# A change to a kernel

A Trainium2 kernel in raw Bass. Each change is traced through the code before it is run; then its result is given, and at the end why.

## The inputs

From the reference program:

~~~python
D_MODEL = 1024
BATCH = 1
SEQ = 512
DEPTH = 2
CHUNK = 64
Q_BLOCK = 128
N_A_LAYERS = DEPTH // 2
N_B_LAYERS = DEPTH - N_A_LAYERS
A_HEADS = 8
A_HEAD_DIM = D_MODEL // (2 * A_HEADS)
B_HEADS = 16
B_HEAD_DIM = D_MODEL // B_HEADS
LEFT_CHUNKS = 8
BAND_CHUNKS = LEFT_CHUNKS + 1
MAX_REL_DIST = 256
D_FF = -(-8 * D_MODEL // (3 * 256)) * 256
ROPE_THETA = 10000.0
LN_EPS = 1e-5
SUBLN_EPS = 1e-5
DEEPNORM_ALPHA = (2 * DEPTH) ** 0.25
DEEPNORM_BETA = (8 * DEPTH) ** -0.25
N_META = 16
EPS = 1e-6
HG_HEADS = 4
HG_DIM = 128
HG_WIDTH = HG_HEADS * HG_DIM
RET_HEADS = 4
RET_DK = 32
RET_DV = 64
RET_QK_WIDTH = RET_HEADS * RET_DK
RET_V_WIDTH = RET_HEADS * RET_DV
ROPE_BASE = 10000.0
LRU_WIDTH = 256
LRU_BLOCKS = 4
LRU_BLOCK = LRU_WIDTH // LRU_BLOCKS
LRU_CONV = 4
LRU_C = 8.0
D_MIX = HG_WIDTH + RET_V_WIDTH + LRU_WIDTH
IN_COLS = sum(IN_SIZES)
IN_SPLITS = tuple(int(s) for s in np.cumsum(IN_SIZES)[:-1])
D_FF_2 = 2816
FFN_CONV = 3
_drawn_inputs = setup_inputs
def setup_inputs(seed=0):
    out = dict(first_inputs(seed))
    for name, value in second_inputs(seed + 1).items():
        if name != "x":
            out[name + "_2"] = value
    return out
def setup_inputs(seed=0):
    import zlib
    import numpy as np
    out = dict(_drawn_inputs(seed))
    spreads = {}
    factors = {'a_subln_g': 4.776,
     'b_rel_bias': 4.545,
     'hg_lb_logits_2': 8.0,
     'hg_norm_g_2': 4.875,
     'ret_norm_g_2': 6.869,
     'lru_gate_a_b_2': 64.0,
     'lru_gate_i_b_2': 33.25,
     'norm_ffn_g_2': 2.955,
     'ffn_conv_b_2': 5.587,
     'final_norm_g_2': 8.014,
     'lru_conv_b_2': 5.985}
    for name, (base, spread) in spreads.items():
        noise = np.random.default_rng([zlib.crc32(name.encode()), seed]).standard_normal(out[name].shape)
        drawn = base * np.exp(spread * noise) if base else spread * noise
        out[name] = __import__('jax').numpy.asarray(drawn.astype(out[name].dtype))
    for name, factor in factors.items():
        out[name] = (out[name] * factor).astype(out[name].dtype)
    return out
~~~

## The kernel

This version passes the check below. Parts that the changes do not touch are left out, as marked.

~~~python
import math
from contextlib import ExitStack
import numpy as np
import concourse.bass as bass
from concourse import mybir
D = 1024
T = 528
META = 16
FF = 2816
NF = FF // 128
ALPHA = 4.0 ** 0.25
RAW = 3
# ... lines 13 to 51 left out
        w = f"m_in{l}"
        widest(w, 1024)
        for h in range(4):
            for c in (1536, 0, 512):
                cols(w, c + 128 * h)
        cols(w, 2816)
        cols(w, 2944)
        wide(w, 2304)
        for c in (2560, 2048, 2176, 3072, 3200, 2688):
            cols(w, c)
        for m in range(8):
            cols(f"m_out{l}", 128 * m)
        ffn(f"g_in{l}", f"g_out{l}")
    return plan
def param_columns():
    at, n = {}, 0
    for name, k in (("ln_g", 32), ("ln_b", 32), ("subln", 1), ("lam", 256), ("nmix", 16), ("nffn", 16),
                    ("nfin", 8), ("lb", 8), ("hgn", 2), ("retn", 2), ("lcw", 16), ("lcb", 4), ("gab", 4),
                    ("gib", 4), ("lru", 4), ("fcw", 264), ("fcb", 88)):
        at[name] = n
        n += k
# ... lines 73 to 81 stand in the diff
            yield from flatten(x)
    elif w is not None:
# ... lines 84 to 98 stand in the diff
def build(nc, wts, xT, mT, pp, cst, cstm, tA, tR, dt_h, biasT, gates, out):
    F = mybir.dt.float32
    R = mybir.dt.float32r
    U8 = mybir.dt.uint8
    ALU = mybir.AluOpType
    ACT = mybir.ActivationFunctionType
    AX = mybir.AxisListType
    plan = unit_plan()
    pc, npp = param_columns()
    pe, act, dve, pool, sp = (Queue(n) for n in ("pe", "act", "dve", "pool", "sp"))
    ctx = ExitStack()
    with ctx:
        def sb(name, shape, dt=F, c=ctx):
            return c.enter_context(nc.sbuf_tensor(name, shape, dt))
        X = sb("X", [128, 8, T])
        XH = sb("XH", [128, 8, T], R)
        XL = sb("XL", [128, 8, T], R)
        raw = sb("raw", [128, RAW, 2048])
        WH = sb("WH", [128, NS, 1024], R)
        WL = sb("WL", [128, NS, 1024], R)
        PP = sb("PP", [128, npp])
        C = sb("C", [128, CN])
        rstd = sb("rstd", [128, T])
        small = sb("small", [128, 64])
        lbvs = [sb(f"lbv{l}", [128, 32]) for l in range(2)]
        P = ctx.enter_context(nc.psum_tensor("P", [128, 4096], F))
        sems = {n: ctx.enter_context(nc.semaphore("s_" + n)) for n in ("pe", "act", "dve", "pool")}
        raw_sem = [ctx.enter_context(nc.semaphore(f"s_raw{i}")) for i in range(RAW)]
        out_sem = ctx.enter_context(nc.semaphore("s_out"))
        nload = [0]
        issue = {"sp": nc.sync.dma_start, "act": nc.scalar.dma_start, "pool": nc.gpsimd.dma_start}
# ... lines 130 to 136 stand in the diff
        ones_mean = C[:, CM:CM + 128]
        ones_head = C[:, CG:CG + 128]
        ones_ret = C[:, CB:CB + 128]
        perm_a = C[:, CPA:CPA + 128]
        perm_r = C[:, CPR:CPR + 128]
        mask_uv = sb("mask_uv", [1, 192], mybir.dt.bfloat16)
        mask_u = mask_uv[:, 0:128]
        mask_v = mask_uv[:, 128:192]
        eps5 = C[:, CE:CE + 1]
        eps6 = C[:, CE + 1:CE + 2]
        def par(name, i, n=1):
            return PP[:, pc[name] + i:pc[name] + i + n]
        ld_x = [load(act, X[:, k, META:T], xT[:, k, :]) for k in range(8)]
        ld_c = load(pool, C[:, :], cst)
        ld_p = load(pool, PP[:, :], pp)
        ld_m = load(pool, X[:, :, 0:META], mT)
        bank_free = [[] for _ in range(8)]
        mask_ready = [pool(do(nc.gpsimd.memset, mask_uv[:, 0:64], 1.0)),
                      pool(do(nc.gpsimd.memset, mask_uv[:, 64:128], 0.0)),
                      pool(do(nc.gpsimd.memset, mask_uv[:, 128:192], NEG))]
# ... lines 157 to 164 left out
        def release(banks, *toks):
            for b in banks:
                bank_free[b] = list(toks)
# ... lines 168 to 174 left out
        def load_chunks(upto):
            while st["load"] <= upto and 2 * st["load"] < len(plan):
# ... lines 177 to 179 left out
                t = sp(do(nc.sync.dma_start, raw[:, s, 0:n], wts[c, :, 0:n]),
                       raw_done.get(c - RAW))
                t.sem, t.val = raw_sem[s], 16 * (c // RAW + 1)
                raw_tok[c] = t
                st["load"] += 1
        def convert(u):
            c, s = u // 2, u % NS
            load_chunks(c)
            a = length(u - 1) if u % 2 else 0
            n = length(u)
            src = raw[:, c % RAW, a:a + n]
            th = act(do(nc.scalar.activation, WH[:, s, 0:n], src, ACT.Copy), raw_tok[c], pe_done.get(u - NS))
            if st["share"] and u % 2:
                tl = pool(do(nc.gpsimd.tensor_tensor, WL[:, s, 0:n], src, WH[:, s, 0:n].bitcast(F), ALU.subtract), th)
            else:
                tl = dve(do(nc.vector.tensor_tensor, WL[:, s, 0:n], src, WH[:, s, 0:n].bitcast(F), ALU.subtract), th)
            conv[u] = [th, tl]
            raw_done.setdefault(c, []).append(tl)
        def need(u):
            while st["conv"] <= u:
                convert(st["conv"])
                st["conv"] += 1
        def run_ahead():
            while st["conv"] < min(len(plan), st["cur"] + NS):
# ... lines 204 to 217 stand in the diff
        def until(condition):
            while not condition():
                step()
        class Lanes:
# ... lines 222 to 228 stand in the diff
                        yield from self.tasks[n].pop(0)
                        self.done[n] += 1
                    else:
                        yield
            def wait(self, pairs):
                until(lambda: min(self.done) >= pairs)
            def finish(self):
# ... lines 236 to 249 stand in the diff
            kt = 0
            total = sum(plan[u][2] for u in units)
            for u in units:
                need(u)
                s = u % NS
                wt = conv[u]
                for k in range(plan[u][2]):
                    for i, (wb, xb) in enumerate(((WL, xh), (WH, xl), (WH, xh))):
                        for a, c0, c1 in segs:
                            first = kt == 0 and i == 0
                            lastm = kt == total - 1 and i == 2
                            t = pe(do(nc.tensor.matmul, P[:, a:a + c1 - c0], wb[:, s, 128 * k:128 * k + 128],
                                            xb[:, kt, c0 - lo_col:c1 - lo_col], start=first, stop=lastm),
                                   w0, wt, xready[kt])
                            w0, wt = None, None
                    kt += 1
                    tick()
                pe_done[u] = t
                st["cur"] = u
                run_ahead()
            return t
        def products(us, xh, xl, xready, regions, lo_col=0):
            need(us[-1])
            toks = [None] * len(us)
            wr = [take(r[2]) + conv[u] for u, r in zip(us, regions)]
            for k in range(8):
                for n, (u, (_, segs, _)) in enumerate(zip(us, regions)):
# ... lines 277 to 283 left out
                tick()
            for u, t in zip(us, toks):
# ... lines 286 to 289 left out
        def widest_product(tiles, banks, xready):
            w0 = take(banks)
            for n in range(4):
# ... lines 293 to 295 left out
                for kk in range(2):
                    k = 2 * n + kk
                    for (c0, c1), b in zip(tiles, banks):
# ... lines 299 to 303 left out
                    for _ in tiles:
                        tick()
# ... lines 306 to 309 left out
        def begin_tiles(us, xh, xl, xready, regions, k1, lo_col=0):
            need(us[-1])
            wr = [take(r[2]) + conv[u] for u, r in zip(us, regions)]
            for k in range(k1):
                for n, (u, r) in enumerate(zip(us, regions)):
                    part_tile(u, xh, xl, xready, r, k, lo_col, wr[n])
                    wr[n] = None
                    tick()
        def part_tile(u, xh, xl, xready, region, k, lo_col, waits):
            for i, (wb, xb) in enumerate(((WL, xh), (WH, xl), (WH, xh))):
                for a, c0, c1 in region[1]:
                    t = pe(do(nc.tensor.matmul, P[:, a:a + c1 - c0], wb[:, u % NS, 128 * k:128 * k + 128],
                              xb[:, k, c0 - lo_col:c1 - lo_col], start=(k == 0 and i == 0), stop=(k == 7 and i == 2)),
                           waits, xready[k])
            return t
        def end_tile(u, xh, xl, xready, region, k1, lo_col=0):
            for k in range(k1, 8):
                t = part_tile(u, xh, xl, xready, region, k, lo_col, None)
                tick()
            pe_done[u] = t
            st["cur"] = u
            run_ahead()
            return t
        def wide_product(u, tiles, region_of, consume, xready):
            need(u + 1)
            for n, (c0, c1) in enumerate(tiles):
                o, banks = region_of(n)
                w0 = take(banks)
                for k in range(8):
                    s, kk = (u + k // 4) % NS, k % 4
                    for i, (xb, wb) in enumerate(((XL, WH), (XH, WL), (XH, WH))):
                        t = pe(do(nc.tensor.matmul, o, xb[:, k, c0:c1], wb[:, s, 256 * kk:256 * kk + 256],
# ... lines 342 to 348 stand in the diff
            run_ahead()
        unit = [0]
        def units(n):
            u = unit[0]
            unit[0] += n
            return list(range(u, u + n))
        def ones_sum(m, src, region, first, last, waits, lo_col=0):
            ap, segs, banks = region
            for a, c0, c1 in segs:
                t = pe(do(nc.tensor.matmul, P[:, a:a + c1 - c0], m, src[:, c0 - lo_col:c1 - lo_col],
                                                             start=first, stop=last), waits)
            return t
        def inv_root(dst, src, eps, waits):
            a = act(do(nc.scalar.activation, dst, src, ACT.Ln, bias=eps), waits)
            return a, act(do(nc.scalar.activation, dst, dst, ACT.Exp, scale=-0.5), a)
        def split(src, h, l, waits, hw):
            th = act(do(nc.scalar.activation, h, src, ACT.Copy), waits, hw)
            tl = dve(do(nc.vector.tensor_tensor, l, src, h.bitcast(F), ALU.subtract), th, waits, hw)
            return th, tl
        tmp = [sb(f"tmp{i}", [128, T]) for i in range(4)]
        tmp_free = [[] for _ in range(4)]
# ... lines 370 to 387 left out
        def residual_ln(l, j, tiles):
# ... lines 389 to 410 left out
            for m in range(8):
# ... lines 412 to 414 left out
                s = act(do(nc.scalar.activation, q[:, C1], X[:, m, C1], ACT.Square), c, fr)
# ... lines 416 to 423 left out
            for m in range(8):
                i, q, fr = temp()
                a = dve(do(nc.vector.tensor_tensor, q[:, C1], X[:, m, C1], rstd[:, C1], ALU.mult), te, cen[m], fr)
                h = feeds and act(do(nc.scalar.activation, XH[:, m, C1], q[:, C1], ACT.Identity,
                                     bias=PP[:, b0 + m:b0 + m + 1], scale=PP[:, g0 + m:g0 + m + 1]), a, x_read)
                f = act(do(nc.scalar.activation, X[:, m, C1], q[:, C1], ACT.Identity, bias=PP[:, b0 + m:b0 + m + 1],
# ... lines 430 to 440 left out
        def phase_fence():
            return [q.last for q in (pe, act, dve)]
# ... lines 443 to 464 left out
        def rope_tile(region, t, dst, dst_free, scale, table, perm, C0, prm_region):
            while len(soon) > 1:
                soon.pop(0)()
# ... lines 468 to 471 left out
            a = act(do(nc.scalar.activation, q[:, 0:n], region[0], ACT.Copy, scale=scale), t, qraw_free[i])
# ... lines 473 to 489 left out
        def decays(l):
# ... lines 491 to 506 left out
            lam = par("lru", 2 * l, 2)
# ... lines 508 to 530 left out
        def transposes(i, src, aT, bank, waits, afree):
            w = take([bank]) + waits
# ... lines 533 to 535 left out
            v = act(do(nc.scalar.activation, aT[:, 0:i + 1, 128 * i:128 * i + 128],
                                           P[:, 512 * bank:512 * bank + 128 * (i + 1)].rearrange("p (j c) -> p j c", c=128),
                                           ACT.Copy), t, afree)
            release([bank], v)
            return t, v
        def attn_a(h, g, lane, qk_ready, v_ready):
            b0 = 2 + 2 * lane
            Q, K, V = QT[g % 2], KT[g % 2], VN
# ... lines 544 to 549 left out
            for i in range(4):
# ... lines 551 to 570 left out
                yield
                yield
# ... lines 573 to 575 left out
                yield
# ... lines 577 to 580 left out
                                               aT[:, j, 128 * j:512], start=(j == 0), stop=(j == 3)), w)
            aT_free[lane] = [t]
            att_last[lane] = t
            att_of.setdefault(g, []).append(t)
            yield
            i1, q, fr = temp()
            s = act(do(nc.scalar.activation, q[:, 0:512], P[:, o:o + 512], ACT.Square), t, fr)
            yield
            t_ms = pe(do(nc.tensor.matmul, P[:, 512 * b0:512 * b0 + 512], ones_head, q[:, 0:512], start=True, stop=True),
                      s, take([b0]))
            yield
            a, b = inv_root(q[:, 0:512], P[:, 512 * b0:512 * b0 + 512], eps5, [t_ms])
            release([b0], a)
            n = dve(do(nc.vector.scalar_tensor_tensor, q[:, 0:512], P[:, o:o + 512], small[:, 3:4], q[:, 0:512],
                                                     ALU.mult, ALU.mult), b, g8)
            release([b0 + 1], n)
            th, tl = split(q[:, 0:512], OH[:, h, :], OL[:, h, :], [n], None)
            tmp_free[i1] = [th, tl]
            o_ready[h] = [th, tl]
        att_last = [None, None]
# ... lines 601 to 607 stand in the diff
                for j in range(2):
                    n = 2 * part + j
                    if early and n < 3:
                        r, t = one(n), early[n]
                    else:
                        r = one(n % 2)
                        t = product(units(1), XH, XL, xr, r)
                    if n == 0 and g >= 2:
                        lanes.wait(g - 1)
                        qk_free[g % 2] = att_of[g - 2]
                    ready.append(rope_tile(r, t, dst[g % 2][:, j, :], qk_free[g % 2], 0.125 if part == 0 else 1.0,
                                           cosA, perm_a, (META, T), one(6)))
            while soon:
                soon.pop(0)()
            if g % 2 == 0:
                t = widest_product(nat, (0, 1, 6, 7), xr)
                lanes.wait(g)
                vt = []
                for n, bk in enumerate((0, 1, 6, 7)):
                    v = act(do(nc.scalar.activation, VN[:, n, :], P[:, 512 * bk:512 * bk + 512], ACT.Copy), t, att_last)
                    release([bk], v)
                    vt.append(v)
            for n in range(2):
# ... lines 631 to 637 stand in the diff
        residual_ln(0, 0, lambda m, r: end_tile(us[m], OH, OL, o_ready, r, 6, META) if m < 3 else
                    product(units(1), OH, OL, o_ready, r, lo_col=META))
        ph.close()
        def swiglu(l):
            ph = ExitStack()
            fence = phase_fence()
            HH = sb(f"HH{l}", [128, NF, 512], R, ph)
            HL = sb(f"HL{l}", [128, NF, 512], R, ph)
            hr = []
            early = products(units(3), XH, XL, xr, [one(0), one(1), one(2)])
            def tile(n):
                if n == 5 + 2 * l:
                    decays(l)
                r = one(n % 4)
                return r, early[n] if n < 3 else product(units(1), XH, XL, xr, r)
            for m in range(NF):
                rg, tg = tile(2 * m)
                i, q, fr = temp()
                a = act(do(nc.scalar.activation, q[:, 0:512], rg[0], ACT.Silu), tg, fr)
                release(rg[2], a)
                ru, tu = tile(2 * m + 1)
# ... lines 659 to 685 left out
        def attn_b(tile, g, lane, qk_ready, v_ready):
            b0 = 2 + 2 * lane
            Q, K, V = QB[g % 2], KB_[g % 2], VB
# ... lines 689 to 694 left out
            for half in range(2):
# ... lines 696 to 700 left out
                for i in range(4):
# ... lines 702 to 715 left out
                    yield
                    yield
                    t, v = transposes(i, p, aT, b0, [c], aT_free[lane])
                    pr_free[lane] = [t]
                    ev.append(v)
                    yield
                bt_free[slot] = [c]
                o = 512 * (b0 + 1)
                w = take([b0 + 1]) + ev + v_ready
                for j in range(4):
                    t = pe(do(nc.tensor.matmul, P[s0:s0 + 64, o + 128 * j:o + 512],
                                                          V[:, j, vc + s0:vc + s0 + 64],
                                                          aT[:, j, 128 * j:512], start=(j == 0), stop=(j == 3)), w)
                aT_free[lane] = [t]
                yield
                oe.append(t)
            att_last[lane] = t
            att_of.setdefault(g, []).append(t)
            ob = oB[lane]
            a = act(do(nc.scalar.activation, ob[:, :], P[:, o:o + 512], ACT.Copy), oe, ob_free[lane])
            release([b0 + 1], a)
            th, tl = split(ob[:, :], OH2[:, tile, :], OL2[:, tile, :], [a], fence)
            ob_free[lane] = [th, tl]
            o_ready[tile] = [th, tl]
# ... lines 740 to 746 stand in the diff
                for j in range(2):
                    n = 2 * part + j
                    if early and n < 3:
                        r, t = one(n), early[n]
                    else:
                        r = one(n % 2)
                        t = product(units(1), XH, XL, xr, r)
                    if n == 0 and g >= 2:
                        lanes.wait(g - 1)
                        qk_free[g % 2] = att_of[g - 2]
                    a = act(do(nc.scalar.activation, dst[g % 2][:, j, :], r[0], ACT.Copy, scale=0.125 if part == 0 else 1.0), t, qk_free[g % 2])
                    release(r[2], a)
                    ready.append(a)
            if g % 2 == 0:
                t = widest_product(nat, (0, 1, 6, 7), xr)
                lanes.wait(g)
                vt = []
                for n, bk in enumerate((0, 1, 6, 7)):
                    v = act(do(nc.scalar.activation, VB[:, n, :], P[:, 512 * bk:512 * bk + 512], ACT.Copy), t, fence, att_last)
                    release([bk], v)
                    vt.append(v)
            for n in range(2):
# ... lines 769 to 775 stand in the diff
        residual_ln(1, 0, lambda m, r: end_tile(us[m], OH2, OL2, o_ready, r, 6, META) if m < 3 else
                    product(units(1), OH2, OL2, o_ready, r, lo_col=META))
        ph.close()
        swiglu(1)
        squares = {}
        def add_square(m):
            i, q, fr = temp()
            squares[m] = (i, q, act(do(nc.scalar.activation, q[:, :], X[:, m, :], ACT.Square), x_done[m], fr))
        def sum_square(m):
            i, q, s = squares.pop(m)
            ms = two(3)
            t = ones_sum(ones_mean, q, ms, m == 0, m == 7, [s, ld_c] + (take(ms[2]) if m == 0 else []))
            tmp_free[i] = [t]
            squares["all"] = t
        def rms(g0, final=False):
            ms = two(3)
            if not final:
                need(st["cur"] + NS)
            a, b = inv_root(rstd[:, :], ms[0], eps6, [squares.pop("all"), rstd_free])
            release(ms[2], a)
            for m in range(8):
# ... lines 797 to 799 left out
                if final:
                    tok = load(sp, out[:, m, :], q[:, C1], n)
# ... lines 802 to 822 left out
        def mixer(l):
# ... lines 824 to 834 left out
            Qs = (Q0, rstd)
            G2 = sb(f"hG2{l}", [128, T], F, ph)
            tab = sb(f"tab{l}", [128, 2, T], F, ph)
            dec = [sb(f"dec{l}{i}", [128, T], F, ph) for i in range(2)]
            gw = sb(f"gw{l}", [128, 4, 128], F, ph)
            LX = sb(f"LX{l}", [128, 2, T + 3], F, ph)
            ld_mask = load(pool, maskw[:, :], cstm, fence)
            ld_tab = load(pool, tab[:, :, :], tR, fence)
            ld_gw = load(pool, gw[:, :, :], gates[l, :, :, :], fence)
            first = {}
            def fr(name):
                if name in first:
                    return first[name]
                return fence
            lb_ready, sp_ready = layer_const[l]
            lbv = lbvs[l]
            sc_zero = pool(do(nc.gpsimd.memset, SC[:, :], 0.0), fence)
            sm_zero = pool(do(nc.gpsimd.memset, SM[:, :], 0.0), fence)
            lx_zero = pool(do(nc.gpsimd.memset, LX[:, :, 0:3], 0.0), fence)
            first["SC"] = [sc_zero]
# ... lines 855 to 861 stand in the diff
            vi_ready, vr_ready = [], []
            def nat5_region(n):
                b = 2 * (n % 2) + (n // 2) % 2
                return P[0:(16 if n == 0 else 128), 512 * b:512 * b + 256], [b]
            def keep(dst, c0, lst):
                def f(n, o, t):
                    k = 16 if n == 0 else 128
                    v = act(do(nc.scalar.activation, dst[0:k, n, c0:c0 + 256], o, ACT.Copy), t, fence)
                    lst.append(v)
                    return [v]
                return f
            def out_split(src, k, waits, ti):
                th, tl = split(src, GH[:, k, :], GL[:, k, :], waits, fence)
                if ti is not None:
                    tmp_free[ti] = [th, tl]
                g_ready[k] = [th, tl]
                return [th, tl]
            g_ready = [None] * 8
            def segments(c0, c1):
                return [(a, b) for a, b in ((c0, min(c1, 264)), (max(c0, 264), c1)) if a < b]
# ... lines 882 to 886 left out
            def hgrn(h, toks):
                zA, zK, zQ, zG = toks
                Q = Qs[h % 2]
                Gb = (G, G2)[h % 2]
                now = {"A": zA, "B": pool(do(nc.gpsimd.memset, B[:, :], 1.0), fr("B"))}
                scd = SC[:, 0:2560].rearrange("p (j c) -> p j c", c=640)[:, :, 0:128]
                done = []
                def prep(lev):
                    if lev < 0:
                        return Q, K, [zQ, zK]
# ... lines 897 to 899 left out
                    if lev < 2:
                        d1 = dve(do(nc.vector.tensor_tensor, qa[:, :], Q[:, :], A[:, :], ALU.mult), now["A"], zQ, qb_free[b])
                    else:
                        d1 = dve(do(nc.vector.tensor_tensor, QAv[:, :, 1, :], Qv[:, :, 1, :], Av[:, :, 1, :], ALU.mult),
                                 now["A"], zQ, qb_free[b])
                    if lev == 0:
                        kb, d2 = K, zK
                    elif lev < 3:
                        d2 = dve(do(nc.vector.tensor_tensor, kb[:, :], K[:, :], B[:, :], ALU.mult), now["B"], zK, qb_free[b])
                    else:
                        d2 = dve(do(nc.vector.tensor_tensor, KBv[:, :, 0, :], Kv[:, :, 0, :], Bv[:, :, 0, :], ALU.mult),
                                 now["B"], zK, qb_free[b])
# ... lines 912 to 921 left out
                for lev in range(-1, 7):
# ... lines 923 to 944 left out
                    yield
                dense = []
                for lev, blocks in ((7, ((0, 128, 256), (2, 384, 512))), (8, ((0, 256, 512), (1, 256, 512)))):
# ... lines 948 to 965 left out
                    for js, c0, c1, oo in evs:
                        v = act(do(nc.scalar.activation, SC[:, 512 * js + c0:512 * js + c1], P[:, oo:oo + c1 - c0], ACT.Copy),
# ... lines 968 to 970 left out
                    yield
                t = pe(do(nc.tensor.matmul, P[0:16, 512 * 5:512 * 6], KBs[1][:, 0:16], QAs[1][:, META:T], start=True, stop=True),
                       d1, d2, take([5]))
                v = act(do(nc.scalar.activation, SM[:, META:T], P[0:16, 512 * 5:512 * 6], ACT.Copy), t, fr("SM"))
                release([5], v)
                dense.append(v)
                qb_free[1] = [t]
                acc = done
                yield
                first["A"] = first["B"] = first["K"] = first[f"Q{h % 2}"] = [d1, d2, t]
                reg = two(3)
                w = take(reg[2]) + dense + acc + vi_ready
                o = 1024 * 3 + 248
                for a, b in segments(0, T):
                    t = pe(do(nc.tensor.matmul, P[:, o + a:o + b], VI[0:16, 0, 128 * h:128 * h + 128], SM[:, a:b],
                                                        start=True, stop=False, skip_group_check=True), w)
                for j in range(4):
                    s0 = META + 128 * j
                    for a, b in segments(s0, T):
                        t = pe(do(nc.tensor.matmul, P[:, o + a:o + b], VI[:, 1 + j, 128 * h:128 * h + 128], SC[:, 512 * j + a - META:512 * j + b - META],
                            start=False, stop=True, skip_group_check=True), w)
                first["SC"] = first["SM"] = [t]
                hg_scored.append(h)
                yield
                i, q, f_ = temp()
                s = act(do(nc.scalar.activation, q[:, :], reg[0], ACT.Square), t, f_)
# ... lines 997 to 1003 stand in the diff
                release(reg[2], n1)
                n2 = dve(do(nc.vector.tensor_tensor, q[:, :], q[:, :], Gb[:, :], ALU.mult), n1, zG)
                out_split(q[:, :], h, [n2], i)
                first[f"G{h % 2}"] = [n2]
                hg_done.append(h)
            def last_of(name):
                return first.get(name, fence)
            t = widest_product([nat5[1], nat5[2], nat5[3], nat5[4], nat5[0]], (0, 1, 2, 3, 4), xr)
            for n, bk in ((1, 0), (2, 1), (3, 2), (4, 3), (0, 4)):
                k = 128 if n else META
                v = act(do(nc.scalar.activation, VI[0:k, n, :], P[0:k, 512 * bk:512 * bk + 512], ACT.Copy), t, fence)
                release([bk], v)
                vi_ready.append(v)
            for h in range(4):
                def tile():
                    r = region()
                    return r, product(units(1), XH, XL, xr, r)
                if h >= 2:
                    until(lambda: h - 2 in hg_done)
                r, t = tile()
                Gb = (G, G2)[h % 2]
                zG = act(do(nc.scalar.activation, Gb[:, :], r[0], ACT.Silu), t, last_of(f"G{h % 2}"))
                release(r[2], zG)
                r, t = tile()
                zQ = act(do(nc.scalar.activation, Qs[h % 2][:, :], r[0], ACT.Silu), t, last_of(f"Q{h % 2}"), rstd_free)
                release(r[2], zQ)
                r, t = tile()
                until(lambda: h == 0 or h - 1 in hg_scored)
                i, q, f_ = temp()
                j, q2, f2 = temp()
                s1 = act(do(nc.scalar.activation, q[:, :], r[0], ACT.Sigmoid), t, f_)
                s2 = act(do(nc.scalar.activation, q2[:, :], r[0], ACT.Sigmoid, scale=-1.0), t, f2)
                release(r[2], s2)
                zA = dve(do(nc.vector.tensor_scalar, A[:, :], q[:, :], lbv[:, 4 + h:5 + h], lbv[:, h:h + 1],
                            ALU.mult, ALU.add), s1, lb_ready, last_of("A"))
# ... lines 1039 to 1045 stand in the diff
                t = product(units(1), XH, XL, xr, r)
                v = act(do(nc.scalar.activation, LX[:, n, 3:T + 3], r[0], ACT.Copy), t, fence)
                release(r[2], v)
                lx_t.append(v)
            u = units(2)
            wide_product(u[0], nat5, nat5_region, keep(VR, 0, vr_ready), xr)
            def ret_gate(n):
                r = region()
                t = product(units(1), XH, XL, xr, r)
                v = act(do(nc.scalar.activation, (G, G2)[n][:, :], r[0], ACT.Silu), t, first[f"G{n}"])
                release(r[2], v)
                gr.append(v)
            until(lambda: 2 in hg_done)
            ret_gate(0)
            until(lambda: 3 in hg_scored)
            LY = (QA, KB)
            LR = [K, Q0, rstd]
            def lru():
                lrf = [first["K"], first["Q0"], first["Q1"]]
                for n in range(2):
                    Y = LR[0]
                    x = LX[:, n, :]
                    def cw(j, n=n):
                        return PP[:, pc["lcw"] + 8 * l + 2 * j + n:pc["lcw"] + 8 * l + 2 * j + n + 1]
                    c = dve(do(nc.vector.tensor_scalar, Y[:, :], x[:, 3:T + 3], cw(3), par("lcb", 2 * l + n), ALU.mult, ALU.add),
                            lx_t[n], lx_zero, lrf[0])
                    for j in range(3):
                        c = dve(do(nc.vector.scalar_tensor_tensor, Y[:, :], x[:, j:j + T], cw(j), Y[:, :], ALU.mult, ALU.add), c)
                    yield
                    rg_ = two(2)
                    t = ones_sum(gw[:, n, :], Y, rg_, True, True, [c, ld_gw] + take(rg_[2]))
                    s1 = act(do(nc.scalar.activation, LR[1][:, :], rg_[0], ACT.Sigmoid, bias=par("gab", 2 * l + n)), t, lrf[1])
                    release(rg_[2], s1)
                    ri = two(2)
                    t = ones_sum(gw[:, 2 + n, :], Y, ri, True, True, [c, ld_gw] + take(ri[2]))
                    s2 = act(do(nc.scalar.activation, LR[2][:, :], ri[0], ACT.Sigmoid, bias=par("gib", 2 * l + n)), t, lrf[2])
                    release(ri[2], s2)
                    yield
                    i, q, f1 = temp()
                    th = act(do(nc.scalar.activation, q[:, :], LR[1][:, :], ACT.Tanh, scale=lbv[:, 24 + n:25 + n]), s1, f1, sp_ready)
                    ea = act(do(nc.scalar.activation, LR[1][:, :], LR[1][:, :], ACT.Exp, scale=lbv[:, 26 + n:27 + n]), th, sp_ready)
                    ix = dve(do(nc.vector.tensor_tensor, Y[:, :], Y[:, :], LR[2][:, :], ALU.mult), s2, t)
                    a2 = dve(do(nc.vector.tensor_tensor, LR[2][:, :], LR[1][:, :], LR[1][:, :], ALU.mult), ea, ix)
                    a3 = dve(do(nc.vector.scalar_tensor_tensor, q[:, :], LR[2][:, :], 1.0, q[:, :], ALU.add, ALU.mult), a2, th)
                    a4 = act(do(nc.scalar.activation, q[:, :], q[:, :], ACT.Sqrt), a3)
                    a5 = dve(do(nc.vector.tensor_tensor, Y[:, :], Y[:, :], q[:, :], ALU.mult), a4, ix)
                    a6 = dve(do(nc.vector.tensor_tensor_scan, q[:, :], LR[1][:, :], Y[:, :], 0.0, ALU.mult, ALU.add), a5, ea)
                    a7 = dve(do(nc.vector.tensor_tensor, q[:, :], q[:, :], LY[n][:, :], ALU.mult), a6, ly_t[n])
                    o = out_split(q[:, :], 6 + n, [a7], i)
                    lrf = [[a5, a6], [a6], [a3]]
                    lr_end[:] = [a5, a6, a7]
                    yield
# ... lines 1098 to 1101 left out
            for n, (dst, name) in enumerate(((QR, "A"), (KR, "B"))):
# ... lines 1103 to 1105 left out
                a = act(do(nc.scalar.activation, qx[:, :], r[0], ACT.Copy), t, qb_free)
# ... lines 1107 to 1119 left out
            def retention():
                while len(dec_free) < 2 or 3 not in hg_done:
                    yield
                dfree = list(dec_free)
                for n in range(2):
# ... lines 1125 to 1127 left out
                    for half in range(2):
# ... lines 1129 to 1150 left out
                        yield
# ... lines 1152 to 1161 left out
                        yield
                    i, q, f1 = temp()
                    a = act(do(nc.scalar.activation, q[:, :], reg[0], ACT.Copy), t, f1)
                    release(reg[2], a)
                    yield
                    r2 = two(2)
                    t = ones_sum(ones_ret, q, r2, True, True, [a] + take(r2[2]))
                    c = dve(do(nc.vector.tensor_tensor, q[:, :], q[:, :], r2[0], ALU.subtract), t)
                    release(r2[2], c)
                    yield
                    k, q2, f2 = temp()
                    s = act(do(nc.scalar.activation, q2[:, :], q[:, :], ACT.Square), c, f2)
                    yield
                    t = ones_sum(ones_ret, q2, r2, True, True, [s] + take(r2[2]))
                    x1, x2 = inv_root(q2[:, :], r2[0], eps6, [t])
                    release(r2[2], x1)
                    c = dve(do(nc.vector.scalar_tensor_tensor, q[:, :], q[:, :], par("retn", l), q2[:, :],
                                                                         ALU.mult, ALU.mult), x2, c)
                    tmp_free[k] = [c]
                    Gb = (G, G2)[n]
                    while len(gr) <= n:
                        yield
# ... lines 1184 to 1202 stand in the diff
            residual(lambda m, r: end_tile(us[m], GH, GL, g_ready, r, 4) if m < 2 else
                     product(units(1), GH, GL, g_ready, r), 3)
            st["share"] = False
            ph.close()
        def conv_glu(l):
            ph = ExitStack()
            fence = phase_fence()
            HH = sb(f"GHH{l}", [128, NF, T], R, ph)
            HL = sb(f"GHL{l}", [128, NF, T], R, ph)
            hr = []
            def conv_tile(r, t, c):
                def w(j):
                    k = pc["fcw"] + 132 * l + 44 * j + c
                    return PP[:, k:k + 1]
                i, y, f_ = temp()
                p = r[0]
                a = act(do(nc.scalar.activation, y[:, :], p, ACT.Identity, bias=par("fcb", 44 * l + c), scale=w(2)), t, f_)
                b = dve(do(nc.vector.scalar_tensor_tensor, y[:, 1:T], p[:, 0:T - 1], w(1), y[:, 1:T], ALU.mult, ALU.add), a)
                b = dve(do(nc.vector.scalar_tensor_tensor, y[:, 2:T], p[:, 0:T - 2], w(0), y[:, 2:T], ALU.mult, ALU.add), b)
                release(r[2], b)
# ... lines 1223 to 1251 left out
        sp(None, outs)
        assert unit[0] == len(plan)
        for q in (pe, act, dve, pool):
            n = 0
            for _, _, t in q.items:
                if t.sem is None and t.used:
                    n += 1
                    t.sem, t.val = sems[q.name], n
        def emit(q, e):
            seen = {}
            mine = sems.get(q.name)
            for what, waits, t in q.items:
                need_ = {}
                for w in waits:
                    k = w.sem.num if hasattr(w.sem, "num") else id(w.sem)
                    if seen.get(k, 0) < w.val:
                        if k not in need_ or need_[k][1] < w.val:
                            need_[k] = (w.sem, w.val)
                for k, (s, v) in need_.items():
                    e.wait_ge(s, v)
                    seen[k] = v
                if what is None:
                    continue
                ins = what[0](*what[1], **what[2])
                if t.sem is not None:
                    ins.then_inc(t.sem, 1 if t.sem is mine else 16)
        block = ctx.enter_context(nc.Block())
        @block.sync
        def _(e):
            emit(sp, e)
        @block.gpsimd
        def _(e):
            emit(pool, e)
        @block.scalar
        def _(e):
            emit(act, e)
        @block.vector
        def _(e):
            emit(dve, e)
        @block.tensor
        def _(e):
            emit(pe, e)
def constants():
    f = np.float32
    c = np.zeros((128, CN), f)
    eye = np.eye(128, dtype=f)
# ... lines 1298 to 1313 left out
    inv = (f(10000.0) ** (-np.arange(0, 64, 2, dtype=f) / f(64))).astype(f)
    ang = np.arange(512, dtype=f)[:, None] * inv[None, :]
    co, si = np.cos(ang).T, np.sin(ang).T
    ta = np.stack([np.concatenate([co] * 4), np.concatenate([-si, si, -si, si])], 1).astype(f)
    th = (f(10000.0) ** (-np.linspace(0.0, 1.0, 16, dtype=f))).astype(f)
    ang = np.arange(T, dtype=f)[:, None] * th[None, :]
    co, si = np.cos(ang).T, np.sin(ang).T
    tr = np.stack([np.concatenate([co] * 8), np.concatenate([-si, si] * 4)], 1).astype(f)
    h = np.arange(4, dtype=np.float64)
# ... lines 1323 to 1336 left out
def pack_params(p):
    at, n = param_columns()
    out = np.zeros((128, n), np.float32)
    def put(name, a):
        out[:, at[name]:at[name] + a.shape[1]] = a
# ... lines 1342 to 1357 left out
    put("lru", tiles(p["lru_lambda_2"]))
# ... lines 1359 to 1361 left out
def kernel(**inputs):
    import concourse.bacc as _bacc
    from concourse.bass_utils import run_bass_kernel_spmd as _run
    p = {k: np.asarray(v) for k, v in inputs.items()}
# ... lines 1366 to 1388 left out
    args = [nc.dram_tensor("in_" + k, a.shape, mybir.dt.from_np(a.dtype), kind="ExternalInput").ap()
            for k, a in arrays.items()]
    args.append(nc.dram_tensor("out_0", (128, 8, 512), mybir.dt.float32, kind="ExternalOutput").ap())
    build(nc, *args)
    r = _run(nc, [{"in_" + k: a for k, a in arrays.items()}], core_ids=[0])
    o = r.results[0]["out_0"]
    return np.ascontiguousarray(o.transpose(1, 0, 2).reshape(1024, 512).T)[None]
~~~

## The check

Each version is built for the chip and then run in the instruction-level simulator with its race detector on. The run must end, and the outputs must be finite and agree with the reference within bounds. A version can fail by a data race, a semaphore race, a deadlock, NaN or inf, wrong values, a read of memory that it has not written, or a refusal by the build. The simulator fills memory that was never written with NaN and refuses most reads of bytes that still belong to an earlier tile.

## Change 1, to the kernel above

~~~diff
--- before.py
+++ after.py
@@ -73,9 +73,10 @@
     return at, n
 CI, CM, CG, CB, CPA, CPR, CE = 0, 128, 256, 384, 512, 640, 768
 CN = 772
+SLACK = 0.0
 class Tok:
     def __init__(self, eng):
-        self.eng, self.used, self.sem, self.val = eng, False, None, 0
+        self.eng, self.used, self.sem, self.val, self.time = eng, False, None, 0, 0.0
 def flatten(w):
     if isinstance(w, (list, tuple)):
         for x in w:
@@ -84,15 +85,43 @@
         yield w
 def do(method, *args, **named):
     return method, args, named
+def columns(ap):
+    n = 1
+    for x in ap.shape[1:]:
+        n *= x
+    return n
+def length_us(name, what):
+    method, args, _ = what
+    if name == "pe":
+        last = args[-1]
+        return (0.21 if last.dtype == mybir.dt.float32r else 0.85) * columns(args[0]) / 512 + 0.01
+    if name == "sp" or len(args) < 2:
+        return 3.0
+    if name == "act":
+        return 0.2 + columns(args[0]) / 1400
+    if name == "dve":
+        return 0.08 + max(columns(args[0]), columns(args[1]) if isinstance(args[1], bass.AP) else 0) / 960
+    return 1.0
 class Queue:
     def __init__(self, name):
         self.name, self.items = name, []
         self.last = None
+        self.clock, self.func = 0.0, None
+    def advance(self, what, waits):
+        t = max([self.clock] + [w.time + 0.1 for w in waits]) + length_us(self.name, what)
+        f = what[1][2] if self.name == "act" and len(what[1]) > 2 else None
+        if f is not None and f not in (mybir.ActivationFunctionType.Copy, mybir.ActivationFunctionType.Square,
+                                       mybir.ActivationFunctionType.Identity):
+            t += 0 if f == self.func else 1.3
+            self.func = f
+        self.clock = t
+        return t
     def __call__(self, what, *waits):
         flat = list(flatten(waits))
         for w in flat:
             w.used = True
         t = Tok(self.name)
+        t.time = self.advance(what, flat) if what else self.clock
         self.items.append((what, flat, t))
         self.last = t
         return t
@@ -130,7 +159,9 @@
         def load(queue, dst, src, *waits):
             s = ctx.enter_context(nc.semaphore(f"s_ld{nload[0]}"))
             nload[0] += 1
+            c = queue.clock
             t = queue(do(issue[queue.name], dst, src), *waits)
+            t.time, queue.clock = t.time + 1.0, c + 0.1
             t.used, t.sem, t.val = False, s, 16
             return t
         ident = C[:, CI:CI + 128]
@@ -204,14 +235,24 @@
                 convert(st["conv"])
                 st["conv"] += 1
         background = []
-        def step():
-            if background:
-                g = background.pop(0)
-                try:
-                    next(g)
-                    background.append(g)
-                except StopIteration:
-                    pass
+        def step(entry=None):
+            if not background:
+                return
+            e = entry or min(background, key=lambda x: x[1])
+            counts = [len(q.items) for q in (act, dve, pool, pe)]
+            try:
+                next(e[0])
+            except StopIteration:
+                background.remove(e)
+                return
+            grown = [len(q.items) - c for q, c in zip((act, dve, pool, pe), counts)]
+            times = [q.clock for q, g in zip((act, dve, pool), grown) if g]
+            if times:
+                e[1] = max(times)
+            elif not grown[3]:
+                e[1] = max(e[1], pe.clock) + 0.05
+        def behind(gen):
+            background.append([gen, 0.0])
         def drain():
             while background:
                 step()
@@ -222,7 +263,7 @@
             def __init__(self):
                 self.tasks, self.done, self.closed = [[], []], [0, 0], False
                 for n in range(2):
-                    background.append(self.run(n))
+                    behind(self.run(n))
             def run(self, n):
                 while self.tasks[n] or not self.closed:
                     if self.tasks[n]:
@@ -236,14 +277,12 @@
                 self.closed = True
                 drain()
         soon = []
-        pace = {"rate": 0.6, "due": 0.0}
-        def tick(w=1.0):
+        def tick():
             while soon:
                 soon.pop(0)()
-            pace["due"] = min(pace["due"] + w * pace["rate"], 3.0)
-            while pace["due"] >= 1.0:
-                pace["due"] -= 1.0
-                step()
+            for e in list(background):
+                if e[1] <= pe.clock + SLACK:
+                    step(e)
         def product(units, xh, xl, xready, region, lo_col=0):
             ap, segs, banks = region
             w0 = take(banks)
@@ -342,7 +381,7 @@
                                         start=(k == 0 and i == 0), stop=(k == 7 and i == 2)),
                                w0, conv[u], conv[u + 1], xready[k])
                         w0 = None
-                    tick(0.5)
+                    tick()
                 release(banks, *consume(n, o, t))
             pe_done[u] = pe_done[u + 1] = t
             st["cur"] = u + 1
@@ -601,7 +640,6 @@
         att_of = {}
         lanes = Lanes()
         for g in range(4):
-            pace["rate"] = (0.5, 0.65, 0.65, 1.0)[g]
             ready = []
             early = products(units(3), XH, XL, xr, [one(0), one(1), one(2)]) if g == 0 else []
             for part, dst in ((0, QT), (1, KT)):
@@ -631,7 +669,6 @@
                 lanes.tasks[n].append(attn_a(2 * g + n, g, n, ready, vt))
         x_read[:] = [pe_done[unit[0] - 1]]
         us = units(3)
-        pace["rate"] = 1.7
         lanes.wait(3)
         begin_tiles(us, OH, OL, o_ready, [ln_region(m) for m in range(3)], 6, META)
         lanes.finish()
@@ -740,7 +777,6 @@
         att_of = {}
         lanes = Lanes()
         for g in range(4):
-            pace["rate"] = (0.5, 1.1, 1.1, 1.6)[g]
             ready = []
             early = products(units(3), XH, XL, xr, [one(0), one(1), one(2)]) if g == 0 else []
             for part, dst in ((0, QB), (1, KB_)):
@@ -769,7 +805,6 @@
                 lanes.tasks[n].append(attn_b(2 * g + n, g, n, ready, vt))
         x_read[:] = [pe_done[unit[0] - 1]]
         us = units(3)
-        pace["rate"] = 2.5
         lanes.wait(3)
         begin_tiles(us, OH2, OL2, o_ready, [ln_region(m) for m in range(3)], 6, META)
         lanes.finish()
@@ -855,7 +890,6 @@
             first["SM"] = [sm_zero]
             rot = [0]
             st["share"] = True
-            pace["rate"] = 0.7
             def region():
                 rot[0] += 1
                 return two(rot[0] % 2)
@@ -997,7 +1031,6 @@
                 yield
                 r2 = two(2)
                 t2 = ones_sum(ones_head, q, r2, True, True, [s] + take(r2[2]))
-                yield
                 a_, b_ = inv_root(q[:, :], r2[0], eps6, [t2])
                 release(r2[2], a_)
                 n1 = dve(do(nc.vector.scalar_tensor_tensor, q[:, :], reg[0], par("hgn", l), q[:, :], ALU.mult, ALU.mult), b_)
@@ -1039,7 +1072,7 @@
                 zK = dve(do(nc.vector.tensor_scalar, K[:, :], q2[:, :], lbv[:, 4 + h:5 + h], float(128 ** -0.5),
                             ALU.mult, ALU.mult), s2, lb_ready, last_of("K"))
                 tmp_free[i], tmp_free[j] = [zA], [zK]
-                background.append(hgrn(h, (zA, zK, zQ, zG)))
+                behind(hgrn(h, (zA, zK, zQ, zG)))
             lx_t, ly_t, gr = [], [], []
             for n in range(2):
                 r = region()
@@ -1184,19 +1217,18 @@
                     c = dve(do(nc.vector.tensor_tensor, q[:, :], q[:, :], Gb[:, :], ALU.mult), c, gr[n])
                     out_split(q[:, :], 4 + n, [c], i)
                     yield
-            background.append(retention())
+            behind(retention())
             for n in range(2):
                 r = region()
                 t = product(units(1), XH, XL, xr, r)
                 v = act(do(nc.scalar.activation, LY[n][:, :], r[0], ACT.Gelu_apprx_tanh), t, qb_free)
                 release(r[2], v)
                 ly_t.append(v)
-            background.append(lru())
+            behind(lru())
             until(lambda: 3 in hg_done)
             ret_gate(1)
             x_read[:] = [pe_done[unit[0] - 1]]
             us = units(2)
-            pace["rate"] = 1.5
             begin_tiles(us, GH, GL, g_ready, [two(0), two(1)], 4)
             drain()
             rstd_free[:] = lr_end
~~~

### Trace

**Step 1. The hunks in order.**
- `SLACK`, `Tok.time`: Python-side bookkeeping.
- `columns`, `length_us`, `Queue.advance`: estimate a clock per queue. No instruction is added.
- `load`: sets `t.time` and rewinds `queue.clock`.
- `step`, `behind`: background entries become `[gen, time]`.
- `Lanes`: uses `behind`.
- `tick`: steps every entry with `e[1] <= pe.clock + SLACK`.
- `wide_product`: `tick(0.5)` becomes `tick()`.
- `pace["rate"]` lines: removed in both attentions and the mixer.
- `hgrn`: one `yield` removed between the `two(2)` matmul and `inv_root`.
- `background.append(...)` becomes `behind(...)` for `hgrn`, `retention`, `lru`.

No buffer, shape or semaphore changes. What changes is the order in which the queues' items are written.

**Step 2. Does the estimator run on every instruction?** `pe` items pass `(out, lhsT, rhs)`, so `args[-1]` is an access pattern with `dtype`. On `sp`, or with fewer than two arguments, the result is 3.0. A `memset(ap, 1.0)` on pool returns 1.0 without reading its second argument; on dve the `isinstance` test guards it. A load on act has two arguments, so `len(what[1]) > 2` is false and `f` is None. `sp(None, outs)` skips `advance`. The printed waits are flattened tokens, and the old code already set `w.used` on each, so each has `time`. Left-out calls cannot be inspected; every printed form fits.

**Step 3. Can the Python loops hang?** `until` calls `step()`, which takes the entry of least time. A spinning `retention` (`while len(dec_free) < 2 or 3 not in hg_done`) issues nothing, so `e[1] = max(e[1], pe.clock) + 0.05`; after finitely many trips `hgrn(3)` is least. An idle lane behaves likewise. A step issuing only PE work leaves `e[1]` unchanged and is simply stepped again; a generator has finite PE steps. `retention` waiting on `gr` spins until `ret_gate(1)`, which main reaches after `until(lambda: 3 in hg_done)`, and that depends only on hgrn. In `tick`, `list(background)` is a copy, and printed generators never call `tick`, so no entry is removed under another or re-entered. No spin is endless.

**Step 4. Can the chip deadlock?** A token exists only after its item was appended, so every wait points to an earlier item in one global writing order. Whatever order the generators choose, that order satisfies all engines. Weight conversion stays bounded by `st["cur"] + NS`, untouched. No cycle.

**Step 5. Attention: are tokens read before they are set?** `qk_free[g % 2] = att_of[g - 2]` follows `lanes.wait(g - 1)`: at g=2, both lanes have `done >= 1`, so the pair of g=0 is in `att_of[0]`. At g=3, `done >= 2` covers g=1. Overwriting `VN` at g=2 follows `lanes.wait(2)`, so `att_last` in both lanes is from g=1. `lanes.wait(3)` precedes `begin_tiles(..., 6, META)`, which reads `o_ready[0..5]`; heads 6 and 7 are written by `lanes.finish()` before `end_tile` reads k=6,7. These are counts, not paces. Banks: a lane holds `2+2*lane` and the next, and its tasks run in sequence, so yields between `take` and `release` there meet no second taker. Main uses 0, 1, 6, 7 in that loop. Closed for the A side; attn_b prints the same structure, but its choice of `slot` for the bias tile is left out.

**Step 6. The shared banks `two(2)` in the mixer.** Takers are hgrn's tail, `lru` and `retention`. Should one take the pair while another has not released it, it would get stale tokens and overwrite a bank before its reader. In `lru`, each `ones_sum(... take(rg_[2]))` and its `release` stand with no yield between. In the printed retention tail, the `yield` follows `release(r2[2], c)`, and the second use goes from take to `release(r2[2], x1)` unbroken. In hgrn the removed `yield` lay exactly between `take(r2[2])` and `release(r2[2], a_)`; now that span is atomic too. With `hgrn(3)` tail and `lru` both live during `until(lambda: 3 in hg_done)`, this matters and it closes: each take sees the previous release.

**Step 7. `two(3)` held across yields.** hgrn(h) takes it, scores, yields, writes Square, yields, then finishes with `release(reg[2], n1)`. Could hgrn(h+1) take it first? h+1 is created only after `h - 1 in hg_scored` (shifted by one), then needs eight levels and the dense steps before its own `take`. After scoring, h's time is unchanged and lies at or before `pe.clock`, since PE waited on `dense`. On the next tick h, earlier in the list, writes Square and gets `act.clock`. One step remains for it. Each level of h+1 advances DVE by up to about 0.6 us per tensor op at T=528, and PE waits on those tokens, so `pe.clock` passes h's time in a few levels. Main cannot create h+2 before `h - 2 in hg_done` (shifted by two: h itself is done). `retention` waits for `3 in hg_done`. There is no hard guard here, only a wide margin; the bank numbers in the left-out level lines are not seen.

**Step 8. The four `tmp` slots.** Taking them as a rotation, as `temp()` suggests (its body is left out), a holder is in danger when four later takes occur before its free list is set. hgrn(h) holds one over one yield; main's `i, j` pair for h+1 adds two: three. In the last stretch retention holds `i` through its tail, takes `k`, and `lru` takes two in all, each atomic until `out_split`: four slots, so no slot repeats inside a hold. In `attn_a` each lane takes one per task.

**Step 9. Aliased buffers.** `lru` writes K, Q0, rstd on `first["K"]`, `first["Q0"]`, `first["Q1"]`. It is created after `until(lambda: 3 in hg_scored)`, and those entries are set before `hg_scored.append(h)`. `ret_gate(0)` on `first["G0"]` follows `2 in hg_done`; `ret_gate(1)` follows `3 in hg_done`, and `first["G1"]` is set before that append. `begin_tiles(..., 4)` reads `g_ready[0..3]`: heads 0 to 3 are done by then. `drain()` precedes `end_tile` and `rstd_free[:] = lr_end`. Closed.

**Step 10. Semaphores.** Engine increments are numbered from the final item order after all issue is settled (`n += 1` in queue order), and each `load` call has its own semaphore; the weight chunks share `raw_sem` with growing counts, each reload waiting on `raw_done.get(c - RAW)`. The clock in `load` never reaches `emit`. Nothing ambiguous arises.

**Step 11. Weighing.** The change reorders independent work; correctness rests on tokens, counts and atomic take-release spans. The riskiest access is the PSUM pair `two(2)` shared by hgrn, `lru` and `retention`; it is closed by `release(r2[2], a_)` now following its take with no yield. What remains is the margin on `two(3)` and unseen ring slots. The forecast is a pass; if it fails, a data race on a held bank or slot would be the likeliest form.

Verdict before the run: it passes the check (chance of passing: 79 in 100).

### Result

The version passed the check.

## Why change 1 passed

A near version failed with a data race:

~~~text
PsumBankConflict: PSUM bank conflict (core 0): Activation READ(P) and the earlier PE WRITE(P) both use PSUM bank 4, partitions 0-31, and nothing orders them: the earlier instruction is PE instruction #6273 and engine Activation is only synchronized with PE instructions through #6269.
Prior Instruction I-14619 :  PE Matmult out=[dt.float32@P_set+2432:[[4096, 128], [1, 128]]] in=[dt.float32@hQA0_set+400:[[528, 128], [1, 128]], dt.float32@hK0_set+400:[[528, 128], [1, 128]]] start_tensor_calc=False stop_tensor_calc=True tile_size=(128, 128) tile_position=(0, 0) 
[cut]
~~~

From that version to this one:

~~~diff
--- before.py
+++ after.py
@@ -1032,5 +1032,4 @@
                 r2 = two(2)
                 t2 = ones_sum(ones_head, q, r2, True, True, [s] + take(r2[2]))
-                yield
                 a_, b_ = inv_root(q[:, :], r2[0], eps6, [t2])
                 release(r2[2], a_)
~~~

The easiest place to break was the tail of `hgrn`, between `ones_sum(ones_head, q, r2, ... take(r2[2]))` and `release(r2[2], a_)`. The deciding rule is read from the printed `release` and from the uses of `take`, whose body is left out: `take` returns what the last `release` stored, so a span from take to release must contain no `yield` in which another generator can take the same bank.

The near version differs only by a `yield` there. Its message fits `two(2)`, whose region starts at 1024*2+248 = 2296, in bank 4. The PE write at 2432 = 512*4+384 multiplies `hQA0` by `hK0`, which in `prep` is level 0 of a head. It is likely a later head, resumed in the gap, taking bank 4 on stale tokens. The Activation read is likely the `Ln` of `inv_root`: it knew PE through #6269, while the write was #6273. The bytes lie inside the `two(2)` region.

With the `yield` gone, `a_` and the release are written in the same step as `t2`, so a later take of bank 4 waits for `a_`.

Before the change the `yield` was there under the round-robin `step` paced by `tick`; likely that interleaving alone kept the head levels out. The new `tick` steps every entry whose time has come. The PSUM page calls such a bank overlap a hardware error.

The trace in hindsight. The forecast was right. Step 6 decided it: the removed `yield` makes take to release one span. Two statements, in steps 6 and 5, are false.

Step 6: "Takers are hgrn's tail, `lru` and `retention`". The printed dense code also uses `take([5])`, half of `two(2)`, and the message shows level 0 writing bank 4. The live rival was thus a later head as well.

Step 5: "Main uses 0, 1, 6, 7 in that loop". At g=0 `early` also uses `one(2)`, by its name bank 2, before any lane task is appended.

Steps 7 and 8 rested on left-out lines: the level banks and `temp()`. The pass settles, for this schedule in the simulator, the `two(3)` margin and the slot doubt.

To carry over. When a change alters which generator is resumed next, list every taker of each shared PSUM bank, level and dense blocks included, and check that no `yield` lies between a `take` and its `release` in which another generator can take the same bank.
